# A change to a kernel

A Trainium2 kernel in raw Bass. Each change is traced through the code before it is run; then its result is given, and at the end why.

## The inputs

From the reference program:

~~~python
D_MODEL = 1024
BATCH = 1
SEQ = 512
DEPTH = 1
ATTN_HEADS = 8
HEAD_DIM = 64
ATTN_WIDTH = ATTN_HEADS * HEAD_DIM
CONV_WIDTH = D_MODEL - ATTN_WIDTH
CONV_KERNEL = 31
D_FF = 2816
FFN_KERNEL = 3
BLOCK_Q = 128
IN_WIDTH = 3 * ATTN_WIDTH + 2 * CONV_WIDTH
EPS = 1e-6
MIX_WIDTH = D_MODEL
HG_HEADS = 4
HG_DK = 128
HG_DV = 128
HG_KEY_WIDTH = HG_HEADS * HG_DK
HG_VAL_WIDTH = HG_HEADS * HG_DV
HG_CHUNK = 64
ATT_HEADS = 8
ATT_KV_HEADS = 2
ATT_GROUP = ATT_HEADS // ATT_KV_HEADS
ATT_HD = 64
ATT_Q_WIDTH = ATT_HEADS * ATT_HD
ATT_KV_WIDTH = ATT_KV_HEADS * ATT_HD
WINDOW = 128
ATT_BLOCK = 128
HG_COLS = 2 * HG_KEY_WIDTH + 2 * HG_VAL_WIDTH
ATT_COLS = ATT_Q_WIDTH + 2 * ATT_KV_WIDTH
IN_COLS = HG_COLS + ATT_COLS
CONV_W = 3
_drawn_inputs = setup_inputs
def setup_inputs(seed=0):
    out = dict(first_inputs(seed))
    for name, value in second_inputs(seed + 1).items():
        if name != "x":
            out[name + "_2"] = value
    return out
def setup_inputs(seed=0):
    import zlib
    import numpy as np
    out = dict(_drawn_inputs(seed))
    spreads = {}
    factors = {'norm1_g': 3.983,
     'q_norm_g': 8.0,
     'k_norm_g': 8.0,
     'conv_dw_b': 4.268,
     'conv_ln_g': 5.813,
     'conv_ln_b': 8.0,
     'norm2_g': 4.181,
     'ffn_dw_b': 8.0,
     'norm_mix_w_2': 3.323,
     'b_attn_2': 47.008,
     'hg_norm_w_2': 18.988,
     'sinks_2': 64.0,
     'norm_ffn_w_2': 12.406,
     'conv_b_2': 17.893,
     'final_norm_w_2': 22.957}
    for name, (base, spread) in spreads.items():
        noise = np.random.default_rng([zlib.crc32(name.encode()), seed]).standard_normal(out[name].shape)
        drawn = base * np.exp(spread * noise) if base else spread * noise
        out[name] = __import__('jax').numpy.asarray(drawn.astype(out[name].dtype))
    for name, factor in factors.items():
        out[name] = (out[name] * factor).astype(out[name].dtype)
    return out
~~~

## The kernel

This version passes the check below. Parts that the changes do not touch are left out, as marked.

~~~python
from contextlib import ExitStack
import concourse.bass as bass
from concourse import mybir
ALU = mybir.AluOpType
ACT = mybir.ActivationFunctionType
F32 = mybir.dt.float32
F32R = mybir.dt.float32r
I32 = mybir.dt.int32
AX = mybir.AxisListType
P = 128
SEQ = 512
TT = SEQ // P
DM = 1024
KD = DM // P
DFF = 2816
KF = DFF // P
NUP = KF // 2
EPS = 1e-6
CK = 31
CT = 4
PAD = CK - 1
NEG = -1e30
U_IN, U_OUT, U_UP, U_DOWN = 0, 20, 28, 72
U_IN2, U_OUT2, U_UP2, U_DOWN2, U_END = 94, 116, 124, 168, 190
C_N1, C_N2, C_NM, C_NF = 0, 8, 16, 24
C_CB, C_LG, C_LB, C_LL, C_HG = 32, 36, 40, 44, 52
# ... lines 27 to 35 stand in the diff
STATS = (0, 1, 4, 11, 14)
OUT_TILES = ((0, 0, 5), (1, 0, 6), (2, 0, 7), (3, 0, 0), (0, 1, 1), (1, 1, 2), (2, 1, 3), (3, 1, 4))
ZOFF = (0, 640, 1024, 512)
ZLEN = (512, 384, 256, 128)
ZW = 1280
# ... lines 41 to 45 left out
):
    with ExitStack() as ctx:
        def sb(name, shape, dt=F32, stack=ctx):
            return stack.enter_context(nc.sbuf_tensor(name, shape, dt))
        def sem(name):
            return ctx.enter_context(nc.semaphore(name))
        xT = sb("xT", [P, KD, SEQ])
        h_hi = sb("h_hi", [P, KD, SEQ], F32R)
        h_lo = sb("h_lo", [P, KD, SEQ], F32R)
# ... lines 55 to 58 left out
        ones = sb("ones", [P, P])
        par = sb("par", [P, 4, P])
        small = sb("small", [P, 64])
        stat, rstd, ss0, mhalf = (small[:, 4 * n:4 * n + 4] for n in range(4))
        sinkb, gq8 = small[:, 16:24], small[:, 24:25]
        sq = sb("sq", [P, 2, SEQ])
        diag = sb("diag", [P, TT, P])
        htmp = sb("htmp", [P, 2, SEQ])
        rbs = sb("rbs", [P, SEQ])
        with ExitStack() as early:
            glu = sb("glu", [P, CT, PAD + SEQ + 2], stack=early)
            cy = sb("cy", [P, CT, SEQ], stack=early)
            qk = sb("qk", [P, 8, SEQ], stack=early)
            vtok = sb("vtok", [P, TT, SEQ], stack=early)
            sel = sb("sel", [P, 8, 16], stack=early)
            selT = sb("selT", [16, 8, P], stack=early)
            nvar = sb("nvar", [16, 3, SEQ], stack=early)
            lnone = sb("lnone", [P, P], stack=early)
            nmask = sb("nmask", [P, P], stack=early)
            nmask2 = sb("nmask2", [P, 2, P], F32R, stack=early)
            identr = sb("identr", [P, P], F32R, stack=early)
            ntri_f = sb("ntri_f", [P, P], stack=early)
            ntri = sb("ntri", [P, P], F32R, stack=early)
            nones = sb("nones", [P, P], F32R, stack=early)
            with ExitStack() as start:
# ... lines 84 to 92 stand in the diff
            m_hi = sb("m_hi", [P, 4, SEQ], F32R, stack=mid)
            m_lo = sb("m_lo", [P, 4, SEQ], F32R, stack=mid)
            kT = sb("kT", [P, 2, SEQ], stack=mid)
            vT = sb("vT", [P, SEQ], stack=mid)
            vt2 = sb("vt2", [P, TT, P], stack=mid)
# ... lines 98 to 101 left out
            vh = sb("vh", [P, TT, SEQ], stack=mid)
# ... lines 103 to 106 left out
            with ExitStack() as sliding:
# ... lines 108 to 121 left out
        ps = ctx.enter_context(nc.psum_tensor("ps", [P, 8, SEQ], F32))
        s_raw = [sem(f"s_raw{n}") for n in range(2)]
        s_hi = sem("s_hi")
        s_lo = sem("s_lo")
        s_used = sem("s_used")
# ... lines 127 to 138 left out
        s_par = sem("s_par")
# ... lines 140 to 142 left out
        s_x = sem("s_x")
        s_sq = sem("s_sq")
        s_acc = sem("s_acc")
        s_stat = sem("s_stat")
# ... lines 147 to 149 left out
        s_rb = sem("s_rb")
# ... lines 151 to 154 left out
        s_hlo = sem("s_hlo")
        s_take = sem("s_take")
        s_glu = sem("s_glu")
        s_tap = sem("s_tap")
        s_qsq = sem("s_qsq")
        s_qst = sem("s_qst")
        s_qv = sem("s_qv")
        s_qr = sem("s_qr")
        s_qb = sem("s_qb")
        s_qn = sem("s_qn")
        s_vt = sem("s_vt")
        s_vc = sem("s_vc")
        s_z = sem("s_z")
        s_ab = sem("s_ab")
        s_l = sem("s_l")
        s_sp = sem("s_sp")
        s_spl = sem("s_spl")
        s_tail = sem("s_tail")
        s_w = sem("s_w")
# ... lines 174 to 180 stand in the diff
        s_ls = sem("s_ls")
        s_clo = sem("s_clo")
        s_out = sem("s_out")
        s_t0 = sem("s_t0")
# ... lines 185 to 232 left out
        s_fin = sem("s_fin")
        s_fin2 = sem("s_fin2")
        s_st = sem("s_st")
        def halves(t, m):
# ... lines 237 to 242 stand in the diff
        def unit_raw(u, down):
            pair = w_raw[:, (u // 2) % 2, :]
            if down:
                return pair.rearrange("p (c n) -> p c n", c=2)[:, u % 2, :]
# ... lines 247 to 254 left out
        def _(sp):
            def pair(p, src, at=None, first=False):
                slot = p % 2 if at is None else at
                if not first:
                    sp.wait_ge(s_lo, 2 * p - 2)
# ... lines 260 to 262 left out
                return w[0].rearrange("(k p) n -> p k n", p=P)[:, :, bass.ds(c0, 2 * P)]
            def rows(w, k0):
                return w[0].rearrange("(k p) n -> p k n", p=P)[:, bass.ds(k0, 2), :]
            for t in range(TT):
# ... lines 267 to 273 stand in the diff
            for r0, a in ((C_N2, norm2_g), (C_NM, norm_mix_w_2), (C_NF, norm_ffn_w_2),
                          (C_CB, conv_dw_b), (C_LG, conv_ln_g), (C_LB, conv_ln_b), (C_LL, lb_logits_2),
                          (C_HG, hg_norm_w_2), (C_FB, ffn_dw_b), (C_FB2, conv_b_2), (C_BA, b_attn_2),
                          (C_FN, final_norm_w_2.rearrange("(l n) -> l n", l=1))):
                row(0, r0, a.rearrange("l (c p) -> (l c) p", p=P))
            for r0, a in ((C_QG, q_norm_g), (C_KG, k_norm_g)):
                row(0, r0, a, 0)
                row(0, r0, a, 64)
            for t, a in ((1, ffn_dw_w), (2, conv_w_2), (3, conv_dw_w)):
                row(t, 0, a.rearrange("l k (c p) -> (l k c) p", p=P))
            pair(1, cols(w_in, in_cols[1]), first=True)
            sp.dma_start(sinkb[:], sinks_2.to_broadcast([P, 8])).then_inc(s_sink, 16)
            for n in range(2, len(in_cols)):
                pair(n, cols(w_in, in_cols[n]))
            for n in range(4):
                pair(U_OUT // 2 + n, cols(w_out, 256 * n))
# ... lines 290 to 312 left out
        def _(pool):
# ... lines 314 to 337 left out
            def rest(at, i=0):
                pool.wait_ge(s_hi, at + 4 * i + 1)
                down = is_down(at)
                pool.tensor_tensor(unit_view(w_lo, at, down), unit_raw(at, down),
                                   unit_view(w_hi, at, down).bitcast(F32), ALU.subtract).then_inc(s_lo, 1)
# ... lines 343 to 353 left out
            pool.wait_ge(s_lo, 2)
            rests(U_IN + 2, 2)
            pool.memset(selT[:], 1.0).then_inc(s_const, 1)
            pool.wait_ge(s_const, 14)
            pool.affine_select(out=selT[:], in_=selT[:], compare_op=ALU.is_ge, fill=0.0, base=0,
                               pattern=[[P, 8], [1, P]], channel_multiplier=-64).then_inc(s_const, 1)
            pool.wait_ge(s_const, 15)
            pool.affine_select(out=selT[:], in_=selT[:], compare_op=ALU.is_ge, fill=0.0, base=63,
# ... lines 362 to 395 stand in the diff
                    pool.wait_ge(s_acc, 5 * (n - 1) + m - 1)
                pool.tensor_tensor(htmp[:, 0, :], htmp[:, 0, :], sq[:, m % 2, :], ALU.add).then_inc(s_acc, 1)
            def projected(n, u0):
# ... lines 399 to 402 left out
            projected(1, U_OUT + 4)
# ... lines 404 to 412 left out
            pool.wait_ge(s_used, U_IN2)
            steps = [s_gc, 0]
            def link(ins):
                steps[1] += 1
                ins.then_inc(s_gc, 1)
                pool.wait_ge(s_gc, steps[1])
# ... lines 419 to 461 left out
        def _(act):
            def table(n):
                act.add_instruction(mybir.InstLoadActFuncSet(name=nc.get_next_instruction_name(),
                                                             act_func_set_id=n, ins=[], outs=[]))
            def lead(at, i=0):
                act.wait_ge(s_raw[(at // 2) % 2], 16 * (at // 4 + 1) + 16 * i)
                if at >= 4:
                    act.wait_ge(s_used, at + 4 * i - 3)
                down = is_down(at)
                act.activation(unit_view(w_hi, at, down), unit_raw(at, down), ACT.Copy).then_inc(s_hi, 1)
# ... lines 472 to 475 left out
            for half in range(2):
                act.wait_ge(s_xr, 2 * TT - 1 + half)
                act.activation(xT[:, 4 * half:4 * half + 4, (TT - 1) * P:], chunks(ps[:, 2 + half, :]),
                               ACT.Copy).then_inc(s_xTa, 1)
            act.wait_ge(s_par, 1)
            for k in range(KD):
# ... lines 482 to 484 left out
                act.activation(h_hi[:, k, :], ps[:, 4 + k % 4, :], ACT.Copy,
                               scale=par[:, 0, C_N1 + k:C_N1 + k + 1]).then_inc(s_hhi, 1)
            lead(2)
            lead(3)
            def norm_hi(n):
                for k in range(KD):
                    act.wait_ge(s_ht, k + 1)
                    act.activation(h_hi[:, k, :], htmp[:, k % 2, :], ACT.Copy).then_inc(s_hhi, 1)
            def gain_hi(n, gcol):
                act.wait_ge(s_x, 8 * n)
                for k in range(KD):
                    act.activation(h_hi[:, k, :], xT[:, k, :], ACT.Copy,
                                   scale=par[:, 0, gcol + k:gcol + k + 1]).then_inc(s_hhi, 1)
            for i in range(2):
                for c in range(4):
                    u = 4 * i + c
                    act.wait_ge(s_used, u + 1)
                    if c < 2:
                        act.activation(cy[:, 2 * i + c, :], ps[:, c, :], ACT.Sigmoid).then_inc(s_take, 1)
# ... lines 504 to 566 stand in the diff
                    act.wait_ge(s_stat, STATS[n])
                else:
                    act.wait_ge(s_acc, 5 * (n - 1) + m - 2)
                act.activation(sq[:, m % 2, :] if m else htmp[:, 0, :], xT[:, m, :], ACT.Square).then_inc(s_sq, 1)
            def projected(n, u0, gcol):
                for m in range(KD - 1):
                    lead(u0 + m)
# ... lines 574 to 576 left out
                lead(u0 + KD - 1)
            projected(1, U_OUT + 4, C_N2)
            def ffn(lay, u0, wcol, bcol):
                def quad(i, leads, wait=True):
                    j0 = KF * lay + 2 * i
                    def tap0(c):
                        act.activation(cv[:, c, :], ps[:, c, :], ACT.Identity,
                                       scale=par[:, 1 + lay, bass.ds(2 * KF + 2 * i + c, 1)],
                                       bias=par[:, 0, bass.ds(bcol + 2 * i + c, 1)]).then_inc(s_t0, 1)
                    def silu(c):
                        act.wait_ge(s_conv, j0 + c + 1)
                        act.activation(cv[:, c, :], cv[:, c, :], ACT.Silu).then_inc(s_silu, 1)
                    def hi(c):
                        act.wait_ge(s_gv, j0 + c + 1)
                        act.activation(a_hi[:, bass.ds(2 * i + c, 1), :].rearrange("p a n -> p (a n)"),
                                       cv[:, c, :], ACT.Copy).then_inc(s_ahi, 1)
                    for c in range(4):
                        act.wait_ge(s_used, u0 + 4 * i + c + 1)
# ... lines 595 to 630 left out
            def bias(c):
# ... lines 632 to 748 left out
            for n in range(1, 8, 2):
                t, half, bank = OUT_TILES[n]
# ... lines 751 to 753 left out
        def _(dve):
            counts = {}
            def link(ins, s, base=0):
                counts[s] = counts.get(s, base) + 1
                ins.then_inc(s, 1)
                dve.wait_ge(s, counts[s])
# ... lines 760 to 799 left out
            dve.tensor_copy(nmask2[:], nmask[:, None, :].to_broadcast([P, 2, P])).then_inc(s_cdve, 1)
            for t, n in enumerate(PROWS):
                c = KD if t == 0 else 0
                dve.wait_ge(s_pp, len(PROWS))
                dve.tensor_copy(par[:, t, c:n], ps[:, 3, t * P + c:t * P + n]).then_inc(s_par, 1)
            dve.wait_ge(s_par, 5)
            dve.tensor_scalar(gq8[:], par[:, 0, C_QG:C_QG + 1], 0.125, None, ALU.mult).then_inc(s_cdve, 1)
            def spread(n):
                dve.wait_ge(s_rstd, n)
                dve.tensor_tensor(diag[:], ident[:, None, :].to_broadcast([P, TT, P]),
                                  rstd[:, :, None].to_broadcast([P, TT, P]), ALU.mult).then_inc(s_diag, 1)
            def variance(src, div):
                dve.tensor_scalar(stat[:], src, 1.0 / div, EPS, ALU.mult, ALU.add).then_inc(s_var, 1)
            def normalize(n, rb_n, gcol, bank):
                def rest(k):
                    dve.wait_ge(s_hhi, KD * n + k + 1)
                    dve.tensor_tensor(h_lo[:, k, :], htmp[:, k % 2, :], h_hi[:, k, :].bitcast(F32),
                                      ALU.subtract).then_inc(s_hlo, 1)
                dve.wait_ge(s_rb, rb_n)
                for k in range(KD):
                    if k >= 2:
                        dve.wait_ge(s_hlo, KD * n + k - 1)
                    dve.scalar_tensor_tensor(htmp[:, k % 2, :], xT[:, k, :], par[:, 0, gcol + k:gcol + k + 1],
                                             ps[:, bank, :], ALU.mult, ALU.mult).then_inc(s_ht, 1)
                    if k >= 1:
                        rest(k - 1)
                rest(KD - 1)
            def gain_lo(n, gcol):
                for k in range(KD):
# ... lines 829 to 887 stand in the diff
            def norm(n, rb_n, gcol):
                dve.wait_ge(s_stat, STATS[n] + 3)
                variance(ps[:, 4, 0:TT], DM)
                if gcol is not None:
                    spread(rb_n)
                    normalize(n, rb_n, gcol, 5)
            def norm_later(n, rb_n, gcol, lay):
                gain_lo(n, gcol)
                dve.wait_ge(s_stat, STATS[n] + 3)
                variance(ps[:, 4, 0:TT], DM)
                spread(rb_n)
                if lay:
                    dve.wait_ge(s_scaled, 4 * NUP)
                dve.wait_ge(s_rb, rb_n)
# ... lines 902 to 906 left out
            def ffn(lay):
                def quad(i):
                    j0 = KF * lay + 2 * i
                    def scaled(c):
                        dve.wait_ge(s_used, (U_UP2 if lay else U_UP) + 4 * i + c + 1)
# ... lines 912 to 959 left out
            def maxima(n):
                g = n % 2
                p, w = sm[:, n % 2], smx[:, n % 2]
                lo = P if n < 2 else 0
# ... lines 964 to 1104 left out
            for n in range(0, 8, 2):
                t, half, bank = OUT_TILES[n]
# ... lines 1107 to 1110 left out
        def _(pe):
            def unit_mms(bank, at, k, first, last, hi=h_hi, lo=h_lo, used=False):
                whi, wlo = (unit_view(w, at, False)[:, k, :] for w in (w_hi, w_lo))
                pe.matmul(ps[:, bank, :], whi, hi[:, k, :], start=first, stop=False, skip_group_check=True)
                pe.matmul(ps[:, bank, :], whi, lo[:, k, :], start=False, stop=False, skip_group_check=True)
                mm = pe.matmul(ps[:, bank, :], wlo, hi[:, k, :], start=False, stop=last, skip_group_check=True)
                if used:
                    mm.then_inc(s_used, 1)
            def unit(at, bank, i=0, order=range(KD)):
                pe.wait_ge(s_lo, at + 4 * i + 1)
                for n, k in enumerate(order):
                    unit_mms(bank, at, k, n == 0, n == KD - 1, used=(n == KD - 1))
# ... lines 1123 to 1151 left out
            def scaled_transposes(m):
                if m == 3:
                    pe.wait_ge(s_par, 1)
                if m >= 4:
                    pe.wait_ge(s_hlo, m - 3)
# ... lines 1157 to 1163 left out
            def spread(n, bank):
                pe.wait_ge(s_diag, n)
                pe.matmul(ps[:, bank, :], ones[:], diag[:].rearrange("p t n -> p (t n)"),
                          start=True, stop=True, skip_group_check=True).then_inc(s_rb, 1)
            pe.wait_ge(s_lo, 1)
            for k in range(KD):
                pe.wait_ge(s_hlo, k + 1)
                for c in range(2):
                    if k == 0 and c == 1:
                        pe.wait_ge(s_lo, 2)
                    unit_mms(c, U_IN + c, k, k == 0, k == KD - 1, used=(k == KD - 1))
                if k < 4:
                    scaled_transposes(k + 4)
            pe.wait_ge(s_xTa, 2)
            pe.wait_ge(s_prow, 16 * NPROW)
            for t, n in enumerate(PROWS):
                pe.transpose(ps[:, 3, t * P:t * P + n], prow[0:n, t, :], ident[0:n, 0:n]).then_inc(s_pp, 1)
# ... lines 1181 to 1190 stand in the diff
                        rhs = w[:, :, k * P:(k + 1) * P]
                        mm = pe.matmul(ps[:, t, :].rearrange("p (s n) -> p s n", n=P), a[:, k, t * P:(t + 1) * P], rhs,
# ... lines 1193 to 1225 stand in the diff
                    for b2 in range(b, 4):
                        o = ZOFF[b] + P * (b2 - b)
                        for part in (sp_hi, sp_lo):
                            mm = pe.matmul(zps(h)[:, o:o + ZLEN[b2]], (ntri if b2 == b else nones)[:],
# ... lines 1230 to 1280 stand in the diff
                    sums(4, htmp[:, 0, :], True, False)
# ... lines 1282 to 1298 stand in the diff
                pair_first(u0, n, (0, 1), {3: lambda: stream_sums(n, 7)})
                pe.wait_ge(s_lo, u0 + 3)
                for k in range(KD):
                    if k == 4:
                        spread(rb_n, 5)
                    unit_mms(2, u0 + 2, k, k == 0, k == KD - 1, used=(k == KD - 1))
                unit(u0 + 3, 3)
                with pe.Fori(1, NUP) as i:
                    for c in range(4):
                        pe.wait_ge(s_conv if c < 2 else s_gv, KF * lay + 2 * i + c % 2 - 1)
                        unit(u0 + c, c, i)
            def down(lay, u0, n, m_done, between=lambda: None):
                def product(at, k, m, first=False):
                    hi, lo = (a[:, bass.ds(k, 1), :].rearrange("p a n -> p (a n)") for a in (a_hi, a_lo))
                    whi, wlo = (unit_view(w, at, True) for w in (w_hi, w_lo))
                    for w, a, st in ((whi, hi, first), (whi, lo, False), (wlo, hi, False)):
                        mm = pe.matmul(ps[:, (m + 4) % 8, :], w[:, m * P:(m + 1) * P], a, start=st, stop=False,
                                       skip_group_check=True)
                    return mm
                def ktile(at, k, i=0, first=False):
                    pe.wait_ge(s_lo, at + 4 * i + 1)
# ... lines 1320 to 1380 left out
            def sliding_outputs(n):
                b, g = n // 2, n % 2
                pe.wait_ge(s_pT, n + 1 if n < 2 else 2 * n)
                first = 1 if n < 2 else 0
# ... lines 1385 to 1550 left out
~~~

## The check

Each version is built for the chip and then run in the instruction-level simulator with its race detector on. The run must end, and the outputs must be finite and agree with the reference within bounds. A version can fail by a data race, a semaphore race, a deadlock, NaN or inf, wrong values, a read of memory that it has not written, or a refusal by the build. The simulator fills memory that was never written with NaN and refuses most reads of bytes that still belong to an earlier tile.

## Change 1, to the kernel above

~~~diff
--- before.py
+++ after.py
@@ -27,9 +27,10 @@
 C_FB, C_FB2, C_QG, C_KG, C_BA, C_FN = 53, 75, 97, 98, 99, 105
 PROWS = (113, 66, 66, 124)
 NPROW = 19
-OUT_BANK = (0, 1, 2, 7, 0, 1, 2, 3)
+OUT_BANK = (0, 1, 2, 3, 6, 7, 0, 1)
 AH = 8
-LN_STEPS = 14
+GROUPS = ((0, 4, 1, 5), (2, 6, 3, 7))
+QK_TILE = {8: 0, 9: 1, 10: 4, 11: 5, 16: 2, 17: 3, 18: 6, 19: 7}
 GC = 27
 FILL = (1, 3, 5, 7, 12, 17, 22, 27)
 FILL_K = (4, 4) * 4 + (2, 2, 1, 2, 1) * 4
@@ -84,9 +85,7 @@
                 xtok = sb("xtok", [P, TT, DM], stack=start)
                 xs = sb("xs", [P, TT, DM], stack=start)
                 prow = sb("prow", [P, 4, P], stack=start)
-            with ExitStack() as projecting:
-                sqk = sb("sqk", [P, 8, SEQ], stack=projecting)
-            zl = sb("zl", [P, 3, ZW], stack=early)
+            zl = sb("zl", [P, 4, ZW], stack=early)
             sp_hi = sb("sp_hi", [P, 2, ZW], F32R, stack=early)
             sp_lo = sb("sp_lo", [P, 2, ZW], F32R, stack=early)
         with ExitStack() as mid:
@@ -174,7 +173,8 @@
         s_pv = sem("s_pv")
         s_mhi = sem("s_mhi")
         s_mlo = sem("s_mlo")
-        s_ln = sem("s_ln")
+        s_chi = sem("s_chi")
+        s_lsq = sem("s_lsq")
         s_mean = sem("s_mean")
         s_lc = sem("s_lc")
         s_ly = sem("s_ly")
@@ -237,6 +237,8 @@
             return t.rearrange("p (n two m) -> p n two m", two=2, m=m)
         def chunks(t):
             return t.rearrange("p (c n) -> p c n", n=P)
+        def sqk(n):
+            return (sq if n < 2 else htmp)[:, n % 2, :]
         def zps(h):
             b = 3 * (h % 2)
             return ps[:, b:b + 3, :].rearrange("p b n -> p (b n)")[:, 0:ZW]
@@ -267,7 +269,7 @@
                 sp.dma_start(xtok[:, t, :], x[0, t * P:(t + 1) * P, :]).then_inc(s_xin[t], 16)
             sp.dma_start(prow[C_N1:C_N1 + KD, 0, :], norm1_g.rearrange("l (c p) -> (l c) p", p=P)).then_inc(s_g1, 16)
             A0, B0, V0 = 1536, 2048, 1024
-            in_cols = [B0, A0, B0 + 256, A0 + 256, 0, 256, 512, 768, V0, V0 + 256]
+            in_cols = [B0, A0, B0 + 256, A0 + 256, 0, 512, V0, V0 + 256, 256, 768]
             pair(0, cols(w_in, in_cols[0]), first=True)
             def row(t, r0, src, c0=0):
                 sp.dma_start(prow[r0:r0 + src.shape[0], t, c0:c0 + src.shape[1]], src).then_inc(s_prow, 16)
@@ -362,34 +364,7 @@
                                pattern=[[-P, 8], [-1, P]], channel_multiplier=64).then_inc(s_const, 1)
             rests(U_IN + 4, 16)
             rests(U_OUT, 4)
-            n_ln = [0]
-            def step(ins):
-                n_ln[0] += 1
-                ins.then_inc(s_ln, 1)
-                pool.wait_ge(s_ln, n_ln[0])
-            total, row = sq[:, 0, :], sq[:, 1, :]
-            pool.wait_ge(s_tap, 4 * CK)
-            step(pool.tensor_tensor(total, cy[:, 0, :], cy[:, 1, :], ALU.add))
-            for c in (2, 3):
-                step(pool.tensor_tensor(total, total, cy[:, c, :], ALU.add))
-            pool.wait_ge(s_lc, 1)
-            for c in range(CT):
-                pool.tensor_tensor(cy[:, c, :], cy[:, c, :], row, ALU.subtract).then_inc(s_ln, 1)
-                n_ln[0] += 1
-            pool.wait_ge(s_ln, n_ln[0])
-            step(pool.tensor_tensor(total, cy[:, 0, :], cy[:, 0, :], ALU.mult))
-            for c in range(1, CT):
-                step(pool.tensor_tensor(htmp[:, c % 2, :], cy[:, c, :], cy[:, c, :], ALU.mult))
-                step(pool.tensor_tensor(total, total, htmp[:, c % 2, :], ALU.add))
-            assert n_ln[0] == LN_STEPS
             inverse_root(1)
-            pool.wait_ge(s_lc, 2)
-            for c in range(CT):
-                pool.tensor_tensor(cy[:, c, :], cy[:, c, :], row, ALU.mult).then_inc(s_ly, 1)
-            for c in range(CT):
-                pool.wait_ge(s_mhi, 2 + c + 1)
-                pool.tensor_tensor(h_lo[:, CT + c, :], cy[:, c, :], h_hi[:, CT + c, :].bitcast(F32),
-                                   ALU.subtract).then_inc(s_clo, 1)
             def add_squares(n, m):
                 pool.wait_ge(s_sq, 8 * (n - 1) + m + 1)
                 if m > 1:
@@ -504,63 +479,96 @@
                     else:
                         act.activation(glu[:, 2 * i + c - 2, PAD:PAD + SEQ], ps[:, c, :], ACT.Copy).then_inc(s_take, 1)
                     lead(u + 4)
-            act.wait_ge(s_par, 5)
-            for u in range(8, 16):
+            def take_qk(u, bank):
                 act.wait_ge(s_used, u + 1)
-                act.activation(qk[:, u - 8, :], ps[:, u % 4, :], ACT.Copy).then_inc(s_take, 1)
-                lead(u + 4)
-                act.wait_ge(s_take, u + 1)
-                act.activation(sqk[:, u - 8, :], qk[:, u - 8, :], ACT.Square).then_inc(s_qsq, 1)
+                act.activation(qk[:, QK_TILE[u], :], ps[:, bank, :], ACT.Copy).then_inc(s_take, 1)
+            def square_qk(u, n):
+                act.wait_ge(s_take, n)
+                act.activation(sqk(u % 4), qk[:, QK_TILE[u], :], ACT.Square).then_inc(s_qsq, 1)
+            def scale_root(g):
+                act.wait_ge(s_qv, 5 * g + 1)
+                act.activation(nvar[:, 1, :], nvar[:, 0, :], ACT.Ln).then_inc(s_qr, 1)
+                act.wait_ge(s_qr, 2 * g + 1)
+                act.activation(nvar[:, 1, :], nvar[:, 1, :], ACT.Exp, scale=-0.5).then_inc(s_qr, 1)
             def value(t):
                 if t < TT - 1:
                     act.wait_ge(s_vt, t + 1)
                 else:
-                    act.wait_ge(s_used, 20)
+                    act.wait_ge(s_used, 16)
                 act.activation(vtok[:, t, :], ps[:, t, :], ACT.Copy).then_inc(s_vc, 1)
-            value(0)
-            value(1)
+            def front(h):
+                z = zl[:, h % 4, :]
+                act.wait_ge(s_z, h + 1)
+                if h >= 4:
+                    act.wait_ge(s_pv, (h - 4) // 2 + 1)
+                act.activation(z, zps(h), ACT.Abs).then_inc(s_ab, 1)
+                act.wait_ge(s_ab, 2 * h + 1)
+                act.activation(z, z, ACT.Exp, scale=-1.0).then_inc(s_ab, 1)
+                act.wait_ge(s_ab, 2 * h + 2)
+                act.activation(z, z, ACT.Ln, bias=1.0).then_inc(s_l, 1)
+            def weights(h):
+                act.wait_ge(s_tail, h + 1)
+                act.activation(zl[:, h % 4, :], zps(h), ACT.Exp).then_inc(s_w, 1)
+            def attended_hi(p):
+                act.wait_ge(s_pv, p + 1)
+                act.activation(h_hi[:, p, :], ps[:, 7, :], ACT.Copy).then_inc(s_mhi, 1)
+            for u in range(8, 12):
+                take_qk(u, u % 4)
+                lead(u + 4)
+                square_qk(u, u + 1)
             table(6)
-            act.wait_ge(s_qv, 1)
-            act.activation(nvar[:, 1, :], nvar[:, 0, :], ACT.Ln).then_inc(s_qr, 1)
-            act.wait_ge(s_qr, 1)
-            act.activation(nvar[:, 1, :], nvar[:, 1, :], ACT.Exp, scale=-0.5).then_inc(s_qr, 1)
-            value(2)
-            value(3)
-            for u in range(U_OUT, U_OUT + 4):
-                lead(u)
-            for s in range(AH + 3):
-                if s >= 3 and (s - 3) % 2 == 1:
-                    j = (s - 3) // 2
-                    act.wait_ge(s_pv, 2 * j + 2)
-                    act.activation(h_hi[:, j, :], ps[:, 6, :], ACT.Copy).then_inc(s_mhi, 1)
-                if s == 2:
-                    act.wait_ge(s_mean, 1)
-                    act.activation(sq[:, 1, :], ps[:, 7, :], ACT.Copy).then_inc(s_lc, 1)
-                if s == 6:
-                    act.wait_ge(s_rb, 1)
-                    act.activation(sq[:, 1, :], ps[:, 7, :], ACT.Copy).then_inc(s_lc, 1)
-                if s < AH:
-                    z = zl[:, s % 3, :]
-                    act.wait_ge(s_z, s + 1)
-                    if s >= 3:
-                        act.wait_ge(s_pv, s - 2)
-                    act.activation(z, zps(s), ACT.Abs).then_inc(s_ab, 1)
-                    act.wait_ge(s_ab, 2 * s + 1)
-                    act.activation(z, z, ACT.Exp, scale=-1.0).then_inc(s_ab, 1)
-                    act.wait_ge(s_ab, 2 * s + 2)
-                    act.activation(z, z, ACT.Ln, bias=1.0).then_inc(s_l, 1)
-                if 1 <= s <= AH:
-                    act.wait_ge(s_tail, s)
-                    act.activation(zl[:, (s - 1) % 3, :], zps(s - 1), ACT.Exp).then_inc(s_w, 1)
-                if s == 7:
-                    for c in range(CT):
-                        act.wait_ge(s_ly, c + 1)
-                        act.activation(cy[:, c, :], cy[:, c, :], ACT.Silu, scale=par[:, 0, C_LG + c:C_LG + c + 1],
-                                       bias=par[:, 0, C_LB + c:C_LB + c + 1]).then_inc(s_ls, 1)
-                    for c in range(CT):
-                        act.wait_ge(s_ls, c + 1)
-                        act.activation(h_hi[:, CT + c, :], cy[:, c, :], ACT.Copy).then_inc(s_mhi, 1)
-                    table(6)
+            scale_root(0)
+            for t in range(TT):
+                value(t)
+            lead(16)
+            lead(17)
+            front(0)
+            front(1)
+            lead(18)
+            lead(19)
+            take_qk(16, 7)
+            act.wait_ge(s_qst, 1)
+            square_qk(16, 13)
+            weights(0)
+            take_qk(17, 6)
+            square_qk(17, 14)
+            weights(1)
+            front(2)
+            front(3)
+            take_qk(18, 7)
+            square_qk(18, 15)
+            take_qk(19, 6)
+            square_qk(19, 16)
+            weights(2)
+            lead(20)
+            lead(21)
+            scale_root(1)
+            weights(3)
+            attended_hi(0)
+            front(4)
+            front(5)
+            attended_hi(1)
+            weights(4)
+            weights(5)
+            front(6)
+            front(7)
+            act.wait_ge(s_qst, 2)
+            for c in range(CT):
+                act.wait_ge(s_lc, c + 1)
+                act.activation(sqk(c), cy[:, c, :], ACT.Square).then_inc(s_lsq, 1)
+            attended_hi(2)
+            lead(22)
+            weights(6)
+            lead(23)
+            weights(7)
+            for c in range(CT):
+                act.wait_ge(s_ly, c + 1)
+                act.activation(cy[:, c, :], cy[:, c, :], ACT.Silu, scale=par[:, 0, C_LG + c:C_LG + c + 1],
+                               bias=par[:, 0, C_LB + c:C_LB + c + 1]).then_inc(s_ls, 1)
+            attended_hi(3)
+            for c in range(CT):
+                act.wait_ge(s_ls, c + 1)
+                act.activation(h_hi[:, CT + c, :], cy[:, c, :], ACT.Copy).then_inc(s_chi, 1)
             def squares(n, m):
                 act.wait_ge(s_x, 8 * (n - 1) + m + 1)
                 if m < 3:
@@ -829,59 +837,102 @@
                     dve.wait_ge(s_hhi, KD * n + k + 1)
                     dve.scalar_tensor_tensor(h_lo[:, k, :], xT[:, k, :], par[:, 0, gcol + k:gcol + k + 1],
                                              h_hi[:, k, :].bitcast(F32), ALU.mult, ALU.subtract).then_inc(s_hlo, 1)
-            for i in range(2):
-                dve.wait_ge(s_take, 8 * i // 2 + 4)
+            def gate(i):
+                dve.wait_ge(s_take, 4 * i + 4)
                 for c in range(2):
                     j = 2 * i + c
                     dve.tensor_tensor(glu[:, j, PAD:PAD + SEQ], glu[:, j, PAD:PAD + SEQ], cy[:, j, :],
                                       ALU.mult).then_inc(s_glu, 1)
                 dve.wait_ge(s_glu, 2 * i + 2)
-                t0 = 2 * CK * i
-                for c in range(2):
-                    j = 2 * i + c
-                    dve.tensor_scalar(ps[:, 6 + c, :], glu[:, j, 0:SEQ], par[:, 3, j:j + 1],
+            def tap(i, n, c):
+                j = 2 * i + c
+                total = ps[:, 6 + c, :] if i == 0 else cy[:, j, :]
+                if n == 0:
+                    dve.tensor_scalar(total, glu[:, j, 0:SEQ], par[:, 3, j:j + 1],
                                       par[:, 0, C_CB + j:C_CB + j + 1], ALU.mult, ALU.add).then_inc(s_tap, 1)
-                for n in range(1, CK):
+                    return
+                dve.wait_ge(s_tap, 2 * CK * i + 2 * n + c - 1)
+                dve.scalar_tensor_tensor(cy[:, j, :] if n == PAD else total, glu[:, j, n:n + SEQ],
+                                         par[:, 3, 4 * n + j:4 * n + j + 1], total,
+                                         ALU.mult, ALU.add).then_inc(s_tap, 1)
+            def taps(i, n0, n1):
+                for n in range(n0, n1):
                     for c in range(2):
-                        j = 2 * i + c
-                        dve.wait_ge(s_tap, t0 + 2 * n + c - 1)
-                        dve.scalar_tensor_tensor(
-                            cy[:, j, :] if n == PAD else ps[:, 6 + c, :], glu[:, j, n:n + SEQ],
-                            par[:, 3, 4 * n + j:4 * n + j + 1], ps[:, 6 + c, :],
-                            ALU.mult, ALU.add).then_inc(s_tap, 1)
-            dve.wait_ge(s_qst, 1)
-            link(dve.tensor_scalar(nvar[:, 0, :], ps[0:16, 4, :], 1.0 / 64, EPS, ALU.mult, ALU.add), s_qv)
-            dve.wait_ge(s_qr, 2)
-            link(dve.tensor_tensor(nvar[:, 2, :], nvar[:, 1, :], nvar[:, 1, :], ALU.mult), s_qv)
-            link(dve.tensor_tensor(nvar[:, 2, :], nvar[:, 2, :], nvar[:, 0, :], ALU.mult), s_qv)
-            link(dve.tensor_scalar(nvar[:, 2, :], nvar[:, 2, :], -0.5, 1.5, ALU.mult, ALU.add), s_qv)
-            link(dve.tensor_tensor(nvar[:, 1, :], nvar[:, 1, :], nvar[:, 2, :], ALU.mult), s_qv)
+                        tap(i, n, c)
+            def scale_variance(g):
+                dve.wait_ge(s_qst, g + 1)
+                link(dve.tensor_scalar(nvar[:, 0, :], ps[0:16, 4 + 2 * g, :], 1.0 / 64, EPS, ALU.mult, ALU.add), s_qv)
+            def scale_refine(g):
+                dve.wait_ge(s_qr, 2 * g + 2)
+                link(dve.tensor_tensor(nvar[:, 2, :], nvar[:, 1, :], nvar[:, 1, :], ALU.mult), s_qv)
+                link(dve.tensor_tensor(nvar[:, 2, :], nvar[:, 2, :], nvar[:, 0, :], ALU.mult), s_qv)
+                link(dve.tensor_scalar(nvar[:, 2, :], nvar[:, 2, :], -0.5, 1.5, ALU.mult, ALU.add), s_qv)
+                link(dve.tensor_tensor(nvar[:, 1, :], nvar[:, 1, :], nvar[:, 2, :], ALU.mult), s_qv)
+            def scale_qk(n):
+                g, j = n // 4, GROUPS[n // 4][n % 4]
+                w = gq8[:, 0:1] if j < 4 else par[:, 0, C_KG:C_KG + 1]
+                dve.wait_ge(s_qb, n + 1)
+                dve.scalar_tensor_tensor(qk[:, j, :], qk[:, j, :], w, ps[:, 4 + 2 * g + n % 2, :],
+                                         ALU.mult, ALU.mult).then_inc(s_qn, 1)
+            def head(h):
+                z = zl[:, h % 4, :]
+                dve.wait_ge(s_l, h + 1)
+                link(dve.scalar_tensor_tensor(z, zps(h), 0.0, z, ALU.max, ALU.add), s_sp)
+                if h >= 2:
+                    dve.wait_ge(s_tail, h - 1)
+                link(dve.tensor_copy(sp_hi[:, h % 2, :], z), s_sp)
+                dve.tensor_tensor(sp_lo[:, h % 2, :], z, sp_hi[:, h % 2, :].bitcast(F32),
+                                  ALU.subtract).then_inc(s_spl, 1)
+            def attended_lo(p):
+                dve.wait_ge(s_mhi, p + 1)
+                dve.tensor_tensor(h_lo[:, p, :], ps[:, 7, :], h_hi[:, p, :].bitcast(F32),
+                                  ALU.subtract).then_inc(s_mlo, 1)
+            gate(0)
+            taps(0, 0, CK)
+            gate(1)
+            scale_variance(0)
+            taps(1, 0, 1)
+            scale_refine(0)
+            taps(1, 1, 4)
             dve.wait_ge(s_cdve, 5)
-            for j in range(8):
-                g = gq8[:, 0:1] if j < 4 else par[:, 0, C_KG:C_KG + 1]
-                dve.wait_ge(s_qb, j + 1)
-                dve.scalar_tensor_tensor(qk[:, j, :], qk[:, j, :], g, ps[:, 4 + j % 4, :],
-                                         ALU.mult, ALU.mult).then_inc(s_qn, 1)
-            for s in range(AH + 3):
-                if s >= 3 and (s - 3) % 2 == 1:
-                    j = (s - 3) // 2
-                    dve.wait_ge(s_mhi, j + 1 + (CT if j >= 2 else 0))
-                    dve.tensor_tensor(h_lo[:, j, :], ps[:, 6, :], h_hi[:, j, :].bitcast(F32),
-                                      ALU.subtract).then_inc(s_mlo, 1)
-                if s == 4:
-                    dve.wait_ge(s_stat, 1)
-                    variance(ps[:, 7, 0:TT], CT * P)
-                if s < AH:
-                    z = zl[:, s % 3, :]
-                    dve.wait_ge(s_l, s + 1)
-                    link(dve.scalar_tensor_tensor(z, zps(s), 0.0, z, ALU.max, ALU.add), s_sp)
-                    if s >= 2:
-                        dve.wait_ge(s_tail, s - 1)
-                    link(dve.tensor_copy(sp_hi[:, s % 2, :], z), s_sp)
-                    dve.tensor_tensor(sp_lo[:, s % 2, :], z, sp_hi[:, s % 2, :].bitcast(F32),
-                                      ALU.subtract).then_inc(s_spl, 1)
-                if s == 4:
-                    spread(1)
+            for n in range(4):
+                scale_qk(n)
+            taps(1, 4, 14)
+            head(0)
+            head(1)
+            taps(1, 14, 23)
+            head(2)
+            head(3)
+            taps(1, 23, 26)
+            scale_variance(1)
+            taps(1, 26, 27)
+            scale_refine(1)
+            scale_qk(4)
+            scale_qk(5)
+            attended_lo(0)
+            scale_qk(6)
+            scale_qk(7)
+            taps(1, 27, CK)
+            head(4)
+            head(5)
+            dve.wait_ge(s_mean, 1)
+            for c in range(CT):
+                dve.tensor_tensor(cy[:, c, :], cy[:, c, :], ps[:, 6, :], ALU.subtract).then_inc(s_lc, 1)
+            attended_lo(1)
+            head(6)
+            head(7)
+            attended_lo(2)
+            dve.wait_ge(s_stat, 1)
+            variance(ps[:, 6, 0:TT], CT * P)
+            spread(1)
+            dve.wait_ge(s_rb, 1)
+            for c in range(CT):
+                dve.tensor_tensor(cy[:, c, :], cy[:, c, :], ps[:, 6, :], ALU.mult).then_inc(s_ly, 1)
+            attended_lo(3)
+            for c in range(CT):
+                dve.wait_ge(s_chi, c + 1)
+                dve.tensor_tensor(h_lo[:, CT + c, :], cy[:, c, :], h_hi[:, CT + c, :].bitcast(F32),
+                                  ALU.subtract).then_inc(s_clo, 1)
             def residual(m, bank, sem, value):
                 dve.wait_ge(sem, value)
                 dve.tensor_tensor(xT[:, m, :], xT[:, m, :], ps[:, bank, :], ALU.add).then_inc(s_x, 1)
@@ -1181,10 +1232,9 @@
             unit(U_IN + 2, 2)
             pe.wait_ge(s_par, 5)
             unit(U_IN + 3, 3)
-            with pe.Fori(1, 4) as i:
-                for c in range(4):
-                    pe.wait_ge(s_take, 4 * i + c - 3)
-                    unit(U_IN + c, c, i)
+            for u in range(4, 12):
+                pe.wait_ge(s_take, u - 3)
+                unit(U_IN + u, u % 4)
             def values(t, done, ks=range(KD)):
                 for k in ks:
                     for n, (a, w) in enumerate(((h_hi, w_hi), (h_lo, w_hi), (h_hi, w_lo))):
@@ -1193,33 +1243,31 @@
                                        start=(k == 0 and n == 0), stop=(k == KD - 1 and n == 2), skip_group_check=True)
                 if ks[-1] == KD - 1:
                     mm.then_inc(done, 1) if t < TT - 1 else mm.then_inc(s_used, 4)
-            pe.wait_ge(s_hlo, KD)
-            for j in range(8):
-                pe.wait_ge(s_qsq, j + 1)
-                mm = pe.matmul(ps[0:16, 4, :], sel[:, j, :], sqk[:, j, :], start=(j == 0), stop=(j == 7))
-            mm.then_inc(s_qst, 1)
-            pe.wait_ge(s_lo, 20)
-            for t in range(TT):
-                pe.wait_ge(s_take, 12 + t + 1)
-                values(t, s_vt)
-            pe.wait_ge(s_qv, 5)
-            for j in range(8):
-                if j >= 4:
-                    pe.wait_ge(s_qn, j - 3)
-                pe.matmul(ps[:, 4 + j % 4, :], selT[:, j, :], nvar[:, 1, :], start=True, stop=True).then_inc(s_qb, 1)
-            pe.wait_ge(s_qn, 8)
-            pe.wait_ge(s_vc, 4)
-            def scores(h):
-                j, lo = h // 2, 64 * (h % 2)
-                if h >= 2:
-                    pe.wait_ge(s_w, h - 1)
+            def statistics(g, bank):
+                for n, u in enumerate(range(8 + 8 * g, 12 + 8 * g)):
+                    pe.wait_ge(s_qsq, 4 * g + n + 1)
+                    mm = pe.matmul(ps[0:16, bank, :], sel[:, QK_TILE[u], :], sqk(n), start=(n == 0), stop=(n == 3))
+                mm.then_inc(s_qst, 1)
+            def spread_scale(n):
+                g, j = n // 4, GROUPS[n // 4][n % 4]
+                pe.wait_ge(s_qv, 5 * g + 5)
+                if n % 4 >= 2:
+                    pe.wait_ge(s_qn, n - 1)
+                pe.matmul(ps[:, 4 + 2 * g + n % 2, :], selT[:, j, :], nvar[:, 1, :], start=True, stop=True).then_inc(s_qb, 1)
+            def scores(heads):
+                for h in heads:
+                    if h >= 2:
+                        pe.wait_ge(s_w, h - 1)
                 for b in range(4):
-                    pe.matmul(zps(h)[:, ZOFF[b]:ZOFF[b] + ZLEN[b]], qk[lo:lo + 64, 4 + j, b * P:(b + 1) * P],
-                                   qk[lo:lo + 64, j, b * P:SEQ], start=(b != 3), stop=False, skip_group_check=True)
-                for at, n in ((0, 1), (ZOFF[3], 2), (ZOFF[2], 1)):
-                    mm = pe.matmul(zps(h)[:, at:at + n * P], identr[:], nmask2[:, 0:n, :].rearrange("p a n -> p (a n)"),
-                                   start=False, stop=False, skip_group_check=True)
-                mm.then_inc(s_z, 1)
+                    for h in heads:
+                        j, lo = h // 2, 64 * (h % 2)
+                        pe.matmul(zps(h)[:, ZOFF[b]:ZOFF[b] + ZLEN[b]], qk[lo:lo + 64, 4 + j, b * P:(b + 1) * P],
+                                  qk[lo:lo + 64, j, b * P:SEQ], start=(b != 3), stop=False, skip_group_check=True)
+                for h in heads:
+                    for at, n in ((0, 1), (ZOFF[3], 2), (ZOFF[2], 1)):
+                        mm = pe.matmul(zps(h)[:, at:at + n * P], identr[:], nmask2[:, 0:n, :].rearrange("p a n -> p (a n)"),
+                                       start=False, stop=False, skip_group_check=True)
+                    mm.then_inc(s_z, 1)
             def tails(h):
                 pe.wait_ge(s_spl, h + 1)
                 for b in range(4):
@@ -1230,51 +1278,96 @@
                                            part[:, h % 2, ZOFF[b2]:ZOFF[b2] + ZLEN[b2]],
                                            start=False, stop=False, skip_group_check=True)
                 mm.then_inc(s_tail, 1)
-            def outputs(h):
-                j, lo = h // 2, 64 * (h % 2)
-                pe.wait_ge(s_w, h + 1)
-                if h >= 2 and h % 2 == 0:
-                    pe.wait_ge(s_mlo, j)
+            def outputs(p):
+                pe.wait_ge(s_w, 2 * p + 2)
+                if p:
+                    pe.wait_ge(s_mlo, p)
                 for b in range(4):
-                    mm = pe.matmul(ps[lo:lo + 64, 6, b * P:SEQ], vtok[:, b, h * 64:(h + 1) * 64],
-                                   zl[:, h % 3, ZOFF[b]:ZOFF[b] + ZLEN[b]], start=(b == 0), stop=(b == 3),
-                                   skip_group_check=True)
+                    for h in (2 * p, 2 * p + 1):
+                        lo = 64 * (h % 2)
+                        mm = pe.matmul(ps[lo:lo + 64, 7, b * P:SEQ], vtok[:, b, h * 64:(h + 1) * 64],
+                                       zl[:, h % 4, ZOFF[b]:ZOFF[b] + ZLEN[b]], start=(b == 0), stop=(b == 3),
+                                       skip_group_check=True)
                 mm.then_inc(s_pv, 1)
             def sums(bank, src, start, done):
                 for t in range(TT):
                     mm = pe.matmul(ps[:, bank, t:t + 1], src[:, t * P:(t + 1) * P], ones[:, 0:1],
                                    start=(start and t == 0), stop=done, skip_group_check=True)
                 mm.then_inc(s_stat, 1)
-            def convolution_part(m):
+            def part(u, bank, ks):
+                pe.wait_ge(s_lo, U_IN + u + 1)
+                for k in ks:
+                    unit_mms(bank, U_IN + u, k, k == 0, k == KD - 1, used=(k == KD - 1))
+            def mix(m, ks, first, last):
                 pe.wait_ge(s_lo, U_OUT + m + 1)
-                for k in range(4, KD):
-                    unit_mms(OUT_BANK[m], U_OUT + m, k, k == 4, False)
+                for k in ks:
+                    unit_mms(OUT_BANK[m], U_OUT + m, k, first and k == ks[0], last and k == ks[-1],
+                             used=(last and k == ks[-1]))
+            statistics(0, 4)
+            pe.wait_ge(s_lo, 16)
+            for t in range(TT):
+                pe.wait_ge(s_take, 8 + t + 1)
+                values(t, s_vt)
+                if t == 1:
+                    for n in range(4):
+                        spread_scale(n)
+            pe.wait_ge(s_qn, 4)
+            pe.wait_ge(s_vc, 4)
             pe.wait_ge(s_cdve, 4)
-            for s in range(AH + 2):
-                if s < AH:
-                    scores(s)
-                if s == 1:
-                    pe.wait_ge(s_ln, 3)
-                    pe.matmul(ps[:, 7, :], lnone[:], sq[:, 0, :], start=True, stop=True,
-                              skip_group_check=True).then_inc(s_mean, 1)
-                if s == 5:
-                    spread(1, 7)
-                if 1 <= s <= AH:
-                    tails(s - 1)
-                if s == 3:
-                    pe.wait_ge(s_ln, LN_STEPS)
-                    sums(7, sq[:, 0, :], True, True)
-                if s == 9:
-                    convolution_part(2)
-                if s >= 2:
-                    outputs(s - 2)
-                if s == 8:
-                    pe.wait_ge(s_w, 7)
-                    pe.wait_ge(s_clo, CT)
-                    convolution_part(0)
-                    convolution_part(1)
-                if s == 9:
-                    convolution_part(3)
+            scores((0, 1))
+            pe.wait_ge(s_tap, 2 * CK)
+            part(16, 7, range(8))
+            part(17, 6, range(4))
+            tails(0)
+            part(17, 6, range(4, 8))
+            tails(1)
+            pe.wait_ge(s_take, 13)
+            part(18, 7, range(2))
+            scores((2, 3))
+            part(18, 7, range(2, 8))
+            pe.wait_ge(s_take, 14)
+            part(19, 6, range(8))
+            tails(2)
+            pe.wait_ge(s_take, 16)
+            statistics(1, 6)
+            tails(3)
+            outputs(0)
+            pe.wait_ge(s_mlo, 1)
+            spread_scale(4)
+            spread_scale(5)
+            pe.wait_ge(s_qn, 6)
+            scores((4, 5))
+            spread_scale(6)
+            spread_scale(7)
+            pe.wait_ge(s_qn, 8)
+            outputs(1)
+            pe.wait_ge(s_tap, 4 * CK)
+            for c in range(CT):
+                mm = pe.matmul(ps[:, 6, :], lnone[:], cy[:, c, :], start=(c == 0), stop=(c == CT - 1))
+            mm.then_inc(s_mean, 1)
+            tails(4)
+            tails(5)
+            scores((6,))
+            scores((7,))
+            outputs(2)
+            tails(6)
+            pe.wait_ge(s_lsq, CT)
+            for c in range(CT):
+                for t in range(TT):
+                    mm = pe.matmul(ps[:, 6, t:t + 1], sqk(c)[:, t * P:(t + 1) * P], ones[:, 0:1],
+                                   start=(c == 0 and t == 0), stop=(c == CT - 1), skip_group_check=True)
+            mm.then_inc(s_stat, 1)
+            tails(7)
+            pe.wait_ge(s_w, 7)
+            pe.wait_ge(s_mlo, 3)
+            for m in range(3):
+                mix(m, range(3), True, False)
+            spread(1, 6)
+            outputs(3)
+            mix(3, range(3), True, False)
+            pe.wait_ge(s_mlo, 4)
+            for m in range(4):
+                mix(m, range(3, 4), False, False)
             def stream_sums(n, m):
                 if m == 5:
                     pe.wait_ge(s_acc, 5 * n)
@@ -1282,17 +1375,18 @@
                 else:
                     pe.wait_ge(s_sq, 8 * (n - 1) + m + 1)
                     sums(4, sq[:, m % 2, :], False, m == KD - 1)
-            pe.wait_ge(s_w, AH)
-            pe.wait_ge(s_mlo, 4)
-            for m in range(KD):
-                if m >= 4:
-                    pe.wait_ge(s_x, m - 3)
-                pe.wait_ge(s_lo, U_OUT + m + 1)
-                order = (0, 1, 2, 3) if m < 4 else (4, 5, 6, 7, 0, 1, 2, 3)
-                for k in order:
-                    if m == KD - 1 and k == 1:
-                        stream_sums(1, 5)
-                    unit_mms(OUT_BANK[m], U_OUT + m, k, m >= 4 and k == 4, k == 3, used=(k == 3))
+            pe.wait_ge(s_clo, CT)
+            for m in range(4):
+                mix(m, range(4, KD), False, True)
+            for m in range(4, KD):
+                if m >= 6:
+                    pe.wait_ge(s_x, m - 5)
+                if m < KD - 1:
+                    mix(m, range(KD), True, True)
+                else:
+                    mix(m, range(1), True, False)
+                    stream_sums(1, 5)
+                    mix(m, range(1, KD), False, True)
             stream_sums(1, 6)
             def ffn(lay, u0, n, rb_n):
                 pe.wait_ge(s_x, 16 * lay + 8)
~~~

### Trace

1. The diff hunk by hunk.
 - Constants: OUT_BANK changes; LN_STEPS goes; GROUPS and QK_TILE arrive.
 - Buffers: sqk tensor removed, zl grows from 3 to 4 slots of 1280 floats. `sqk(n)` is now a view of sq (n<2) or htmp.
 - Semaphores: s_ln out, s_chi and s_lsq in.
 - SP: in_cols reordered, so V is units 12..15 and the second q/k columns are units 16..19.
 - Pool: layer-norm arithmetic and its s_ln, s_ly, s_clo increments removed; inverse_root(1) stays.
 - ACT: flat order of take_qk, square_qk, scale_root, value, front, weights, attended_hi, layer-norm squares, Silu and s_chi copies.
 - DVE: gate, taps in pieces, scale_variance/refine/scale_qk in two groups, head, attended_lo, and the layer-norm arithmetic.
 - PE: units 4..11 unrolled, statistics, spread_scale, paired scores, outputs by pair in bank 7, part, mix.

2. Do columns match tiles? Pair 4 is column 0 (units 8,9: tiles 0,1), pair 5 column 512 (10,11: tiles 4,5), pair 8 column 256 (16,17: 2,3), pair 9 column 768 (18,19: 6,7). QK_TILE agrees. V pairs 6 and 7 fill units 12..15, and `mm.then_inc(s_used, 4)` brings s_used to 16, which value(3) waits for.

3. First q/k group. take_qk(8..11) gives s_take 9..12, and `square_qk(u, u + 1)` waits for exactly those. statistics(0, 4) waits s_qsq 1..4 and writes bank 4, giving s_qst 1. DVE has by then done gate(0), 62 taps and gate(1); scale_variance(0) gives s_qv 1. ACT Ln and Exp give s_qr 1 and 2; scale_refine(0) gives s_qv 5. On PE, spread_scale(0..3) sits after values(1), waiting s_qv 5, and s_qn 1 and 2 for n=2,3. ACT needs nothing further from DVE here. DVE's scale_qk(0..3) wait s_qb 1..4. The group completes: s_qb=4, s_qn=4.

4. Are the score banks free? zps(0) is banks 0..2 and zps(1) is 3..5. `pe.wait_ge(s_qn, 4)` releases 4 and 5, and `pe.wait_ge(s_vc, 4)` releases 0..3. Interleaved heads contract partitions 0:64 and 64:128, which are different row tiles. The Trainium skill's PSUM page makes row tiles in one bank a collision; these banks differ.

5. Convolution state. Could tap(1,0,c) overwrite a gate still being read? gate(1) waits s_glu 4 before cy[2] and cy[3] become totals. tap(1,1,0) waits 63, the count after tap(1,0,0). Banks 6 and 7 held the i=0 totals; PE waits s_tap 62 before part(16, 7).

6. Middle of the schedule, all queues.
 - PE: part16, half of part17, tails(0), rest of 17, tails(1), s_take 13, part18 begins, scores((2,3)) at s_w 2.
 - ACT: front 0 and 1, take 16 (s_take 13), square, weights(0) at s_tail 1, take 17 (14), weights(1) at s_tail 2, front 2 and 3.
 - DVE: head(0), head(1), taps to 23, head(2), head(3). head(3) needs s_l 4 and s_tail 2; both come.
 - PE: part18 ends, s_take 14, part19, tails(2) at s_spl 3, s_take 16, statistics(1, 6) at s_qsq 8, tails(3) at s_spl 4.
 No cycle so far. sq and htmp are reused only after `act.wait_ge(s_qst, 1)`.

7. Second scaling group. DVE runs taps 23..25, scale_variance(1) (s_qst 2, bank 6, s_qv 6), tap 26, then scale_refine(1), waiting s_qr 4. ACT reaches scale_root(1) after weights(2) at s_tail 3 and leads 20 and 21, whose s_used needs are 17 and 18, already met. So s_qr is 4 and s_qv reaches 10.

8. outputs(0) on PE waits s_w 2 and has no s_mlo wait, since p is 0. It writes bank 7, where unit 18 was taken under s_take 16, and gives s_pv 1. ACT, after weights(3) at s_tail 4, runs attended_hi(0): it writes h_hi[:, 0, :], last read by part19, which precedes outputs(0) on PE. s_mhi is 1.

9. Who moves next? PE's following lines are `pe.wait_ge(s_mlo, 1)`, `spread_scale(4)`, `spread_scale(5)`. PE stands with s_qb still 4. s_mlo reaches 1 only through attended_lo(0) on DVE. DVE's order after scale_refine(1) is `scale_qk(4)`, `scale_qk(5)`, `attended_lo(0)`. scale_qk(4) begins with `dve.wait_ge(s_qb, n + 1)`, which is s_qb ≥ 5.

10. Could anything else raise s_qb or s_mlo? The shown s_qb increment is inside spread_scale alone, called for 0..3 before this point and for 4 only after the PE wait. The shown s_mlo increment is in attended_lo alone, first called after scale_qk(5). Each wait sits in its own engine's instruction stream, so neither engine can go past it. PE waits for DVE's attended_lo(0) while DVE waits for PE's spread_scale(4). That is a closed cycle, with no dependence on timing.

11. Does an earlier failure precede it? ACT at this point goes to front(4), which waits s_z 5 and stalls too, since scores((4,5)) lies behind PE's wait. Pool needs lead(22), which is after attended_hi(2), so it stalls as well. No Pool action supplies the missing counts.

12. Remaining places, briefly. outputs writes partitions 0:64 and 64:128 of bank 7 with separate starts, so the cleared quadrants do not overlap. zl slot reuse waits s_pv 1 for heads 4 and 5. The zero rows of nvar in a partial group become EPS, so Ln is finite. The layer-norm counts (s_mean, s_lc 4, s_lsq 4, one s_stat) agree. None of these produces an earlier fault. SBUF changes by minus 16 KiB for sqk (in its own scope) and plus 5 KiB for zl; the total cannot be formed, as declarations are left out.

13. Weighing: the cycle between `pe.wait_ge(s_mlo, 1)` ahead of spread_scale(4) and `dve.wait_ge(s_qb, 5)` ahead of attended_lo(0) is certain on every schedule. No race or bad read was found before it. The forecast is that the run stops there with PE, DVE, ACT and Pool all waiting.

Verdict before the run: it deadlocks (chance of passing: 3 in 100).

### Result

The version deadlocked.

~~~text
DeadlockException: Deadlock detected!
simulate(): machine quiescent with 24 timeline(s) still parked — deadlock:
  core 0 I-102: parked on SemWait { wait: SyncWait { sync_type: semaphore, id: 103, ant_name: Some("s_lo"), wait_mode: sem_ge_imm, wait_value: Some(24), wait_reg: None }, receive_overhead_ns: 0 }
  core 0 I-2355: parked on SemWait { wait: SyncWait { sync_type: semaphore, id: 144, ant_name: Some("s_qb"), wait_mode: sem_ge_imm, wait_value: Some(5), wait_reg: None }, receive_overhead_ns: 7 }
  core 0 I-364: parked on SemWait { wait: SyncWait { sync_type: semaphore, id: 102, ant_name: Some("s_hi"), wait_mode: sem_ge_imm, wait_value: Some(23), wait_reg: None }, receive_overhead_ns: 35 }
[cut]
~~~

## Trying a fix

Step 9 found it: the message parks I-2355 on s_qb at 5, DVE's wait in scale_qk(4), and the cut part likely holds PE's wait for s_mlo 1. Bank 7 needs that PE wait, so attended_lo(0) has to come before scale_qk(4).

~~~diff
--- before.py
+++ after.py
@@ -908,7 +908,7 @@
             taps(1, 26, 27)
             scale_refine(1)
+            attended_lo(0)
             scale_qk(4)
             scale_qk(5)
-            attended_lo(0)
             scale_qk(6)
             scale_qk(7)
~~~

attended_lo(0) needs only s_mhi 1, which comes from outputs(0), weights(3) and attended_hi(0), none behind scale_qk(4). Then s_mlo 1 frees spread_scale(4) and spread_scale(5). Bank 7 is read before it is rewritten, and part(19) has finished with h_lo. The later waits were followed through s_clo 4 without a cycle. What remains is a hidden fault in left-out lines, in the space total, or in the bank 7 accumulation groups; these weigh less than the cure. Chance of passing: 83 in 100.

The patched version passed the check.

The run confirms that the reordered DVE stream ends with correct outputs in the simulator; the patched version was not run on a chip. It cures the fault and adds no order beyond what PE's wait already imposed. "has to come before scale_qk(4)" holds only while that wait precedes `spread_scale(4)`, which writes bank 6. With the wait between the two spreads, `attended_lo(0)` could follow `scale_qk(4)`; that overlap stays given up.

## Why change 1 failed

The rule comes from the code: a wait in one engine's stream holds back everything behind it, so an increment must not stand behind a wait that needs the other stream's blocked instruction.

In the passing kernel all eight spreads and `scale_qk` products ended before the first `outputs`, under `pe.wait_ge(s_qn, 8)`, so the two chains never crossed.

The Trainium skill's page on debugging hangs lists unsatisfiable semaphore waits as a cause, so a chip would hang too (not run).

The trace in hindsight. The forecast was right. Steps 9 and 10 decided it, and they hold. The printed message shows DVE's side, the wait for `s_qb` 5; PE's wait for `s_mlo` 1 is not in the printed part and follows from the code. Recounted: `s_qb` is 4 after the first group, and the second group uses banks 6 and 7. Step 11's Pool stall matches the parked `s_hi` wait at 23.

Step 12's space total rested on left-out declarations; the patched version, which changes no buffer, settles it by being built. Its pass also supports steps 2 to 8 and the later counts in the simulator, though not on a chip. The trace named no second fault, and none showed once the cycle was gone.

To carry over. When producer-consumer chains between engines are interleaved, write the issue orders side by side and check, for each wait, that the increment it needs does not stand behind a wait that can be met only by an instruction after the first wait. Such a cycle may also run through more than two engines. Check which bank each write really needs before placing one wait ahead of several writes.
